# A change to a kernel

A Trainium2 kernel in raw Bass. Each change is traced through the code before it is run; then its result is given, and at the end why.

## The inputs

From the reference program:

~~~python
D_MODEL = 1024
BATCH = 1
SEQ = 1024
DEPTH = 2
N_EVEN = (DEPTH + 1) // 2
N_ODD = DEPTH // 2
MLA_HEADS = 8
MLA_NOPE = 64
MLA_ROPE = 32
MLA_V = 64
MLA_Q_RANK = 256
MLA_KV_RANK = 128
MLA_COLS = MLA_Q_RANK + MLA_KV_RANK + MLA_ROPE
MLA_SCALE = (MLA_NOPE + MLA_ROPE) ** -0.5
Q_BLOCK = 128
GDN_HEADS = 8
GDN_DK = 64
GDN_DV = 64
GDN_CONV = 4
GDN_CHUNK = 64
GDN_QKV = GDN_HEADS * (2 * GDN_DK + GDN_DV)
GDN_COLS = GDN_QKV + 2 * GDN_HEADS + GDN_HEADS * GDN_DV
HY_IN = MLA_COLS + GDN_COLS
HY_MIX = MLA_HEADS * MLA_V + GDN_HEADS * GDN_DV
RET_HEADS = 8
RET_DK = D_MODEL // RET_HEADS
RET_DV = 2 * D_MODEL // RET_HEADS
RET_CHUNK = 128
RET_IN = RET_HEADS * (2 * RET_DK + 2 * RET_DV)
RET_MIX = RET_HEADS * RET_DV
N_GROUPS = 4
EXPERTS_PER_GROUP = 8
N_EXPERTS = N_GROUPS * EXPERTS_PER_GROUP
TOP_K_IN_GROUP = 2
EXPERT_FF = 512
MOE_BLOCK = 128
ROPE_BASE = 10000.0
LN_EPS = 1e-5
RMS_EPS = 1e-6
DEEPNORM_ALPHA = (2.0 * DEPTH) ** 0.25
N_MOD = 6
~~~

The reference program's inputs, by name, type and shape:

~~~text
x: float32 [1, 1024, 1024]
c: float32 [1, 1024]
positions: int32 [1, 1024]
ada_w: float32 [2, 1024, 6144]
ada_b: float32 [2, 6144]
ln_mix_g: float32 [2, 1024]
ln_mix_b: float32 [2, 1024]
ln_ffn_g: float32 [2, 1024]
ln_ffn_b: float32 [2, 1024]
hy_w_in: float32 [1, 1024, 2480]
mla_q_norm: float32 [1, 256]
mla_w_uq: float32 [1, 256, 768]
mla_kv_norm: float32 [1, 128]
mla_w_ukv: float32 [1, 128, 1024]
gdn_conv_w: float32 [1, 4, 1536]
gdn_a_log: float32 [1, 8]
gdn_dt_bias: float32 [1, 8]
gdn_norm: float32 [1, 64]
hy_w_out: float32 [1, 1024, 1024]
ret_w_in: float32 [1, 1024, 6144]
ret_gn_g: float32 [1, 2048]
ret_gn_b: float32 [1, 2048]
ret_w_out: float32 [1, 2048, 1024]
moe_w_group: float32 [2, 1024, 4]
moe_b_group: float32 [2, 4]
moe_w_expert: float32 [2, 1024, 32]
moe_b_expert: float32 [2, 32]
moe_w_gate: float32 [2, 32, 1024, 512]
moe_w_up: float32 [2, 32, 1024, 512]
moe_w_down: float32 [2, 32, 512, 1024]
~~~

## The kernel

This version passes the check below. Parts that the changes do not touch are left out, as marked.

~~~python
import math
from contextlib import ExitStack
import numpy as np
import concourse.bass as bass
from concourse import mybir
from concourse.alu_op_type import AluOpType as ALU
P = 128
D = 1024
T = 1024
NT = T // P
KD = D // P
DEPTH = 2
NMOD = 6
# ... lines 14 to 17 left out
HEADS = 8
QR, KVR, ROPE, NOPE, VD = 256, 128, 32, 64, 64
QD = NOPE + ROPE
MLA_COLS = QR + KVR + ROPE
MLA_SCALE = QD ** -0.5
GD = 64
# ... lines 24 to 27 left out
RDK, RDV = 128, 256
RET_MIX = HEADS * RDV
NG, EPG = 4, 8
NE = NG * EPG
FF = 512
PAIRS = 2 * T
NBLK = PAIRS // P + NE
QUAD = 4
NFREQ = RDK // 2
NVEC = DEPTH * NMOD
FIRST = 2
# ... lines 39 to 43 left out
class Chain:
    def __init__(self, eng, sem, base=0):
        self.eng, self.sem, self.base, self.n = eng, sem, base, 0
# ... lines 47 to 52 left out
class Program:
    def __init__(self, nc, io):
        self.nc, self.io = nc, io
        self.keep = ExitStack()
        self.stages, self.left, self.cleared = 0, [], []
    def sb(self, ctx, name, shape, dt=F32):
        return ctx.enter_context(self.nc.sbuf_tensor(name, shape, dt))
    def ps(self, ctx, name, shape, dt=F32):
        return ctx.enter_context(self.nc.psum_tensor(name, shape, dt))
    def sems(self, ctx, tag, *names):
        while self.cleared and self.cleared[0][0] < self.stages:
            for h in self.cleared.pop(0)[1]:
                self.nc.release_semaphore(h)
# ... lines 66 to 71 stand in the diff
            self.nc.clear_and_free_semaphores(list(self.left))
            self.cleared.append((self.stages, [self.nc.alloc_semaphore(f"cleared_{n}", num=n) for n in nums]))
            self.left.clear()
    def stage(self, ctx):
# ... lines 76 to 79 left out
        return ctx.enter_context(self.nc.Block())
def ada_panel(io, v, kk):
    layer, m = v // NMOD, v % NMOD
    return io["ada_w"][layer, kk * P:(kk + 1) * P, m * D:(m + 1) * D]
def constants(g, x):
    nc, io = g.nc, g.io
    k = g.keep
    g.ident = g.sb(k, "ident", [P, P])
    g.ones = g.sb(k, "ones", [P, P])
    g.upto = g.sb(k, "upto", [P, P])
    g.before = g.sb(k, "before", [P, P])
# ... lines 91 to 94 left out
    g.cols = g.sb(k, "cols", [P, P])
    g.convw = g.sb(k, "convw", [P, CONV, CT])
    g.mod = g.sb(k, "mod", [P, DEPTH, NMOD, KD])
# ... lines 98 to 100 left out
    with ExitStack() as ctx:
        rows = g.sb(ctx, "rows", [P, P])
# ... lines 103 to 107 left out
        turn = g.sb(ctx, "turn", [P, NT, NFREQ])
# ... lines 109 to 117 left out
        w_in = g.sems(ctx, "c", *[f"w_in{i}" for i in range(FIRST * KD)])
        block = g.stage(ctx)
# ... lines 120 to 178 left out
        def _(dve):
# ... lines 180 to 213 left out
            dve.tensor_tensor(mod_flat[:, 0:FIRST * KD], pm[:, 0:FIRST * KD], g.cols[:, 0:FIRST * KD], ALU.add)\
                .then_inc(added, 1)
            dve.wait_ge(added, 1)
            dve.tensor_scalar(g.mod[:, 0, 1, :], g.mod[:, 0, 1, :], 1.0, None, ALU.add).then_inc(added, 1)
        @block.scalar
        def _(act):
            act.wait_ge(colsok, 1)
            act.activation(g.cact[:, :], g.cols[:, NV:NV + KD], ACT.Silu).then_inc(cactok, 1)
            for n, table in enumerate((g.sin, g.cos)):
                act.wait_ge(rope_arg, n + 1)
# ... lines 224 to 282 stand in the diff
    def __init__(self, g, ctx):
        sb = lambda name, shape: g.sb(ctx, "gd_" + name, shape)
        self.qkvT = sb("qkvT", [P, CT, T])
        self.beta = sb("beta", [P, NT, HEADS])
        self.gcol = sb("gcol", [P, NT, HEADS])
        self.ek = sb("ek", [P, NT, HEADS])
        self.egs = sb("egs", [P, NT, HEADS // 2])
        self.rows_dram = g.nc.dram_tensor("gd_rows", [NT * HEADS, P], F32).ap()
        self.inv_dram = [[g.nc.dram_tensor(f"gd_inv{k}{u}", [P, HEADS * 64], F32).ap() for u in range(2)] for k in range(2)]
        self.low_dram = [g.nc.dram_tensor(f"gd_low{u}", [64, 256], F32).ap() for u in range(2)]
def gdn_convolve(g, o, d):
    nc, io = g.nc, g.io
    w_dram = io["hy_w_in"][0].rearrange("(k p) n -> p k n", p=P)
    H = HEADS
    NQK = 2 * H * GD // P
    with ExitStack() as ctx:
# ... lines 299 to 301 left out
        rn = [g.sb(ctx, f"gc_rn{u}", [P, T]) for u in range(2)]
# ... lines 303 to 309 left out
        rows = g.sb(ctx, "gc_rows", [NT * H, P])
# ... lines 311 to 319 left out
        w_in = g.sems(ctx, "gc", "w_in0", "w_in1")
        block = g.stage(ctx)
# ... lines 322 to 385 left out
        def _(dve):
# ... lines 387 to 406 left out
            def conv(m):
# ... lines 408 to 414 left out
                for back in range(1, CONV):
                    ins = dve.scalar_tensor_tensor(out=a[:, back:], in0=x[:, 0:T - back],
# ... lines 417 to 475 left out
def hybrid_inputs(g, o):
    nc, io = g.nc, g.io
    w_dram = io["hy_w_in"][0].rearrange("(k p) n -> p k n", p=P)
# ... lines 479 to 483 left out
    with ExitStack() as ctx:
# ... lines 485 to 508 left out
        block = g.stage(ctx)
# ... lines 510 to 530 left out
        def _(pe):
            def mod_columns(v):
# ... lines 533 to 536 left out
                if v % NMOD in (3, 4):
                    i = v // NMOD * 2 + v % NMOD - 3
                    pe.wait_ge(b_in, 16 * DEPTH)
                    for n in range(KD):
                        at = ffn_at + i * KD + n
# ... lines 542 to 583 left out
            for t in range(NT):
# ... lines 585 to 592 left out
                for c0, c1 in ((0, 480), (480, 768)):
                    at = 0 if c0 == 0 else 512
# ... lines 595 to 690 left out
    nc, io = g.nc, g.io
    NB = T // P
# ... lines 693 to 709 left out
        pt = [g.ps(ctx, f"at_pt{u}", [P, 512]) for u in range(2)]
        po = [g.ps(ctx, f"at_po{u}", [P, 512]) for u in range(2)]
        (w_in, krok, staged, kd, qd, kok, qok, scored, maxed, probs, turned, pTok, pv, topd, invd, normed, oTd, oTok) = g.sems(
            ctx, "at", "w_in", "krok", "staged", "kd", "qd", "kok", "qok", "scored", "maxed", "probs", "turned", "pTok",
            "pv", "topd", "invd", "normed", "oTd", "oTok")
        block = g.stage(ctx)
        PAIR = HEADS // 2
        @block.sync
        def _(sp):
            sp.dma_start(wk_all[:, :, :], io["mla_w_ukv"][0].rearrange("p (h n) -> p h n", h=HEADS)[:, :, 0:NOPE])\
                .then_inc(w_in, 16)
# ... lines 721 to 833 left out
def delta_rule(g, o, d):
    nc = g.nc
    H, C, B = HEADS, P, 16
    W = H * GD
    with ExitStack() as ctx:
        sb = lambda name, shape, dt=F32: g.sb(ctx, "dr_" + name, shape, dt)
# ... lines 840 to 844 left out
        LT, AT = ring("LT", 3, [P, H, C]), ring("AT", 3, [P, H, C])
        kdec, v = ring("kdec", 4, [P, H, GD]), ring("v", 3, [P, H, GD])
        U, X, XT = ring("U", 2, [64, B, B]), ring("X", 2, [64, B, B]), ring("XT", 2, [64, B, B])
# ... lines 848 to 861 left out
        S = dict(zip(names, g.sems(ctx, "dr", *names)))
        grow_in, h_in, low_out, u_in, inv_out, inv_in = (
            g.sems(ctx, "dr", f"{n}0", f"{n}1") for n in ("grow_in", "h_in", "low_out", "u_in", "inv_out", "inv_in"))
        block = g.stage(ctx)
# ... lines 866 to 1206 left out
        def _(dve):
# ... lines 1208 to 1238 left out
            def key_products(b):
# ... lines 1240 to 1245 left out
                for i in range(2):
                    for m in range(H // 2):
                        h = 2 * m + i
                        ins = dve.scalar_tensor_tensor(out=LT[b % 3][:, h, :], in0=bank[4 + i][:, m * C:(m + 1) * C],
# ... lines 1250 to 1252 left out
            def carried(r):
                wait("kvm", r + 1)
                for m in range(H // 2):
                    ins = dve.scalar_tensor_tensor(out=state[:, m, :], in0=state[:, m, :], scalar=d.egs[:, r, m:m + 1],
# ... lines 1257 to 1276 left out
            def differences(c):
                dve.wait_ge(grow_in[c % 2], 16 * (c // 2 + 1))
                for h in range(H):
                    ins = dve.scalar_tensor_tensor(out=dec[c % 2][:, h, :], in0=dec[c % 2][:, h, :],
# ... lines 1281 to 1308 left out
class Hybrid:
    def __init__(self, g, ctx):
        self.mixT = g.sb(ctx, "mixT0", [P, KD, T])
        self.ab = g.sb(ctx, "gdn_ab", [P, NT, 2 * HEADS])
        self.gate = g.sb(ctx, "gdn_gate", [P, NT, HEADS * GD])
    def attention_inputs(self, g, ctx):
        self.latT = g.sb(ctx, "latT", [P, 3, T])
        self.krT = g.sb(ctx, "krT", [ROPE, T])
# ... lines 1317 to 1324 stand in the diff
        sb = lambda name, shape: g.sb(ctx, f"{tag}_{name}", shape)
        self.gate_b = sb("gate_b", [P, D])
        self.gain_b = sb("gain_b", [P, D])
        self.bias_b = sb("bias_b", [P, D])
        self.diag = sb("diag", [P, KD, P])
        self.x = [sb(f"x{i}", [P, D]) for i in range(self.NX)]
        self.z = [sb(f"z{i}", [P, D]) for i in range(self.NZ)]
        self.stats = sb("stats", [P, NT, 2, 6])
# ... lines 1333 to 1341 stand in the diff
    def load_x(self, sp, t):
        if t >= self.NX:
            sp.wait_ge(self.S["zsum"], t - self.NX + 1)
        sp.dma_start(self.x[t % self.NX][:, :], self.x_dram[t * P:(t + 1) * P, :])\
# ... lines 1346 to 1352 stand in the diff
                self.load_x(sp, t)
            if t == 1:
# ... lines 1355 to 1361 stand in the diff
                .then_inc(self.S["diagd"], 1)
    def gate_rows(self, pe, banks):
        pe.wait_ge(self.S["diagd"], KD)
        for half in range(2):
            mm = pe.matmul(banks[:, half * 512:(half + 1) * 512], self.g.ones[:, :],
                           self.diag[:, 4 * half:4 * half + 4, :], start=True, stop=True)
        mm.then_inc(self.S["gated"], 1)
    def gate_copy(self, act, banks):
# ... lines 1370 to 1389 stand in the diff
        dve.scalar_tensor_tensor(out=z[:, :], in0=self.x[t % self.NX][:, :], scalar=ALPHA, in1=z[:, :], op0=ALU.mult,
                                 op1=ALU.add).then_inc(S["zsum"], 1)
        dve.wait_ge(S["zsum"], t + 1)
        for half in range(2):
            dve.bn_stats(self.stats[:, t, half, :], z[:, half * 512:(half + 1) * 512]).then_inc(S["stat"], 1)
        dve.wait_ge(S["stat"], 2 * t + 2)
        dve.bn_aggr(self.mv[:, t, :], self.stats[:, t, :, :].rearrange("p a b -> p (a b)")).then_inc(S["moments"], 1)
        dve.wait_ge(S["moments"], 2 * t + 1)
        dve.tensor_scalar(self.rstd[:, t:t + 1], self.mv[:, t, 1:2], LN_EPS, None, ALU.add).then_inc(S["moments"], 1)
    def inverse_root(self, dve, t):
        S, r = self.S, self.rstd[:, t:t + 1]
        dve.wait_ge(S["rooted"], t + 1)
        dve.reciprocal(r, r).then_inc(S["rstdd"], 1)
        dve.wait_ge(S["rstdd"], t + 1)
        dve.scalar_tensor_tensor(out=self.nmr[:, t:t + 1], in0=self.mv[:, t, 0:1], scalar=-1.0, in1=r,
                                 op0=ALU.mult, op1=ALU.mult).then_inc(S["nmrd"], 1)
    def apply_gain(self, dve, t):
        S, z = self.S, self.z[t % self.NZ]
        if t == 0:
            dve.wait_ge(S["rows"], 32)
        dve.wait_ge(S["normed"], t + 1)
# ... lines 1411 to 1425 stand in the diff
            pool.wait_ge(S["rows"], 32)
        pool.wait_ge(S["gained"], t + 1)
        pool.tensor_tensor(z[:, :], z[:, :], self.bias_b[:, :], ALU.add).then_inc(S["done"], 1)
# ... lines 1429 to 1435 stand in the diff
        w_in = g.sems(ctx, tag, *[f"w_in{i}" for i in range(nk // 4)])
        block = g.stage(ctx)
        wr = w.rearrange("(k p) n -> p k n", p=P)
        @block.sync
        def _(sp):
            for c in range(nk // 4):
                sp.dma_start(ws[:, 4 * c:4 * c + 4, :], wr[:, 4 * c:4 * c + 4, :]).then_inc(w_in[c], 16)
            rn.traffic(sp)
        @block.tensor
        def _(pe):
            rn.gate_rows(pe, py[2])
            for t in range(NT):
                if t == 2:
                    pe.wait_ge(rn.S["gatec"], 1)
                if t >= 3:
                    pe.wait_ge(rn.S["zmul"], t - 2)
                for kk in range(nk):
                    for half in range(2):
                        if t == 0 and half == 0 and kk % 4 == 0:
                            pe.wait_ge(w_in[kk // 4], 16)
# ... lines 1456 to 1461 stand in the diff
            rn.vector(dve, proj, py)
        @block.scalar
        def _(act):
            rn.gate_copy(act, py[2])
            rn.scalar(act)
        @block.gpsimd
# ... lines 1468 to 1474 stand in the diff
    QK = 2 * RDK
    W = QK + 2 * RDV
# ... lines 1477 to 1483 stand in the diff
        place = sb("place", [P, 1])
        rate = sb("rate", [P, 2, HEADS])
        decay = sb("decay", [P, 2, HEADS])
        chunk_decay = sb("chunk_decay", [P, HEADS])
        qk = [sb(f"qk{i}", [P, 2, RDK]) for i in range(2)]
        tmp = [sb(f"tmp{i}", [P, 2, HK]) for i in range(2)]
        qkr = [sb(f"qkr{i}", [P, 2, RDK]) for i in range(4)]
        v = [sb(f"v{i}", [P, RDV]) for i in range(4)]
        gate = [sb(f"gate{i}", [P, RDV]) for i in range(4)]
# ... lines 1493 to 1495 left out
        z = [sb(f"z{i}", [P, RDV]) for i in range(4)]
        stats = [sb(f"stats{i}", [P, 6]) for i in range(2)]
        mv = [sb(f"mv{i}", [P, 2]) for i in range(2)]
        rstd = [sb(f"rstd{i}", [P, 1]) for i in range(2)]
        p_qkv = [g.ps(ctx, f"ret_pqkv{i}", [P, 512]) for i in range(2)]
        p_gate = [g.ps(ctx, f"ret_pgate{i}", [P, 512]) for i in range(2)]
        p_turn = g.ps(ctx, "ret_pturn", [P, 512])
        p_scores = g.ps(ctx, "ret_pscores", [P, 512])
        p_out = g.ps(ctx, "ret_pout", [P, 512])
        p_back = g.ps(ctx, "ret_pback", [P, 512])
# ... lines 1506 to 1530 stand in the diff
            for h in range(HEADS):
                pool.memset(rate[:, 0, h:h + 1], lg[h]).then_inc(S["placed"], 1)
                pool.memset(rate[:, 1, h:h + 1], -lg[h]).then_inc(S["placed"], 1)
                pool.memset(chunk_decay[:, h:h + 1], math.exp(RDK * lg[h])).then_inc(S["placed"], 1)
            pool.wait_ge(S["rows"], 32)
            for s in range(STEPS):
                h, zb = s // NT, z[s % 4][:, :]
                pool.wait_ge(S["norms"], after(s))
                pool.tensor_tensor(zb, zb, gain[:, h, :], ALU.mult).then_inc(S["gained"], 1)
                pool.wait_ge(S["gained"], 3 * s + 1)
                pool.tensor_tensor(zb, zb, bias[:, h, :], ALU.add).then_inc(S["gained"], 1)
                pool.wait_ge(S["gained"], 3 * s + 2)
                pool.tensor_tensor(zb, zb, gate[s % 4][:, :], ALU.mult).then_inc(S["gained"], 1)
        @block.tensor
        def _(pe):
# ... lines 1546 to 1561 left out
            def turn(s):
# ... lines 1563 to 1601 left out
        def _(act):
# ... lines 1603 to 1609 left out
            def take(s):
                h, b = s // NT, s % 4
                act.wait_ge(S["qkv"], after(s))
                act.wait_ge(S["roped"], max(6 * (s - 1), 0))
                act.wait_ge(S["out"], before(s - 3))
                act.copy(v[b][:, :], p_qkv[s % 2][:, QK:512])
                for i in range(2):
                    ins = act.activation(qk[s % 2][:, i, :], p_qkv[s % 2][:, i * RDK:(i + 1) * RDK], ACT.Copy,
                                         scale=decay[:, i, h:h + 1])
                ins.then_inc(S["taken"], 1)
# ... lines 1620 to 1651 left out
        def _(dve):
# ... lines 1653 to 1659 left out
            def rope(s):
# ... lines 1661 to 1666 left out
                x1, x2 = x[:, :, 0:HK], x[:, :, HK:RDK]
# ... lines 1668 to 1705 left out
class Routing:
    def __init__(self, g, ctx, tag):
        self.weight = g.sb(ctx, f"{tag}_weight", [P, NT, 2])
        self.gate = g.sb(ctx, f"{tag}_gate", [P, D // 2])
        self.dest = g.sb(ctx, f"{tag}_dest", [P, 2, NBLK], I32)
        self.token = g.sb(ctx, f"{tag}_token", [P, NBLK + QUAD], I32)
        self.full = g.sb(ctx, f"{tag}_full", [1, NBLK], I32)
        self.expert = g.sb(ctx, f"{tag}_expert", [1, NBLK], I32)
        self.used = g.sb(ctx, f"{tag}_used", [1, 2], I32)
def route(g, tag, r, layer, ew):
    nc, io = g.nc, g.io
    NR = NG + NE
    BIG = 99.0
    with ExitStack() as ctx:
        sb = lambda name, shape, dt=F32: g.sb(ctx, f"{tag}_{name}", shape, dt)
        w = sb("w", [P, KD, NR])
        bias = sb("bias", [P, NR])
# ... lines 1723 to 1731 left out
        gm, gs, gi, m1, m2, i1, i2, ex, tw = (sb(n, [P, NT]) for n in "gm gs gi m1 m2 i1 i2 ex tw".split())
# ... lines 1733 to 1736 left out
        C = sb("C", [P, NT, NE])
# ... lines 1738 to 1746 left out
        B = [sb(f"B{i}", [P, NBLK]) for i in range(2)]
        NX = NBLK - NE
        be = sb("be", [1, NX, NE])
# ... lines 1750 to 1757 left out
        S = dict(zip(names, g.sems(ctx, tag, *names)))
        block = g.stage(ctx)
        @block.sync
        def _(sp):
            sp.dma_start(bias[:, 0:NG], io["moe_b_group"][layer].partition_broadcast(P)).then_inc(S["b_in"], 16)
            sp.dma_start(bias[:, NG:NR], io["moe_b_expert"][layer].partition_broadcast(P)).then_inc(S["b_in"], 16)
            with nc.allow_non_contiguous_dma(reason="the group logits' weights, 16 bytes a row"):
                sp.dma_start(w[:, :, 0:NG], io["moe_w_group"][layer].rearrange("(k p) n -> p k n", p=P))\
                    .then_inc(S["w_in"], 16)
                sp.dma_start(w[:, :, NG:NR], io["moe_w_expert"][layer].rearrange("(k p) n -> p k n", p=P))\
                    .then_inc(S["w_in"], 16)
            ew.first_loads(sp)
        @block.gpsimd
        def _(pool):
            pool.iota(iota_i[:, :], [[1, P]], base=0, channel_multiplier=0).then_inc(S["iotas"], 1)
            pool.iota(tok_i[:, :], [[P, NT]], base=1, channel_multiplier=1).then_inc(S["iotas"], 1)
            pool.tensor_tensor(diag[:, :, :], bc(g.ident[:, :].unsqueeze(1), [P, KD, P]),
                               bc(g.mod[:, layer, 5, :].unsqueeze(2), [P, KD, P]), ALU.mult).then_inc(S["diagd"], 1)
# ... lines 1776 to 1804 left out
        def _(act):
            act.wait_ge(S["grp"], 1)
            act.activation(t4[:, :, :], t4[:, :, :], ACT.Exp).then_inc(S["gexp"], 1)
            act.wait_ge(S["diff"], 1)
            act.activation(ex[:, :], ex[:, :], ACT.Exp).then_inc(S["dexp"], 1)
            act.wait_ge(S["gated"], 1)
            act.copy(r.gate[:, :], pgate[:, :]).then_inc(S["gatec"], 1)
# ... lines 1812 to 1924 left out
class ExpertWeights:
    AHEAD = 3
    def __init__(self, g, ctx, tag, layer):
        io = g.io
        self.g, self.ctx, self.tag = g, ctx, tag
        self.gu = [g.sb(ctx, f"{tag}_gu{u}", [P, 2, KD, FF]) for u in range(self.AHEAD)]
        self.d = [g.sb(ctx, f"{tag}_d{u}", [P, FF // P, D]) for u in range(2)]
        self.gu_in = g.sems(ctx, tag, *[f"gu_in{u}" for u in range(QUAD)])
        self.d_in = g.sems(ctx, tag, "d_in0", "d_in1")
        self.gate_w = io["moe_w_gate"][layer].rearrange("e (p k) f -> e p k f", p=P)
        self.up_w = io["moe_w_up"][layer].rearrange("e (p k) f -> e p k f", p=P)
        self.down_w = io["moe_w_down"][layer].rearrange("e (h p j) n -> e h p j n", p=P, j=2)
# ... lines 1937 to 1946 left out
    def first_loads(self, sp):
        self.load_gu(sp, 0, 0)
        self.load_gu(sp, 1, 1)
        self.load_d(sp, 0, 0)
        self.load_gu(sp, 2, 2)
def experts(g, tag, r, ew, x_dram, y_dram, layer):
    nc, io = g.nc, g.io
# ... lines 1954 to 1957 left out
    shift, scale = g.ffn_mod[:, layer, 0, :], g.ffn_mod[:, layer, 1, :]
    ew.last_slot()
    with ExitStack() as ctx:
        sb = lambda name, shape, dt=F32: g.sb(ctx, f"{tag}_{name}", shape, dt)
# ... lines 1962 to 1974 left out
        S = dict(zip(names, g.sems(ctx, tag, *names)))
        pairs = {n: g.sems(ctx, tag, n + "0", n + "1") for n in "idxd didxd x_in stored".split()}
        block = g.stage(ctx)
# ... lines 1978 to 2055 left out
        def _(pe):
            def turn(m, u):
# ... lines 2058 to 2100 left out
            def gates(m, u, second):
# ... lines 2102 to 2139 left out
        def _(act):
            def take(m, u):
                reach(act, S["xt_a"], m * QUAD + (u + 1))
                reach(act, S["gu_a"], m * QUAD + (u - 1))
                reach(act, S["gu_b"], m * QUAD + (u - 1))
                for j in range(4):
                    ins = act.activation(xT[u % 2][:, j, :], px[0][:, j * P:(j + 1) * P], ACT.Identity,
                                         bias=shift[:, j:j + 1], scale=scale[:, j:j + 1])
                ins.then_inc(S["xa"], 1)
# ... lines 2149 to 2168 left out
        def _(dve):
            def take(m, u):
                reach(dve, S["xt_b"], m * QUAD + (u + 1))
                reach(dve, S["gu_a"], m * QUAD + (u - 1))
                reach(dve, S["gu_b"], m * QUAD + (u - 1))
                for j in range(4):
                    ins = dve.tensor_scalar(xT[u % 2][:, 4 + j, :], px[1][:, j * P:(j + 1) * P], scale[:, 4 + j:5 + j],
                                            shift[:, 4 + j:5 + j], ALU.mult, ALU.add)
                ins.then_inc(S["xd"], 1)
# ... lines 2178 to 2202 left out
            with dve.Fori(1, quads_used(dve)) as m:
                for u in range(QUAD):
                    back = (m, u - 1) if u else (m - 1, QUAD - 1)
                    hid_copy(*back)
                    take(*((m, u + 1) if u < QUAD - 1 else (m + 1, 0)))
                    hidden(m, u)
                    half_copy(*back)
# ... lines 2210 to 2216 stand in the diff
        sb = lambda name, shape: g.sb(ctx, f"{tag}_{name}", shape)
        gain_b, bias_b = sb("gain_b", [P, D]), sb("bias_b", [P, D])
        x = [sb(f"x{b}", [P, D]) for b in range(NR)]
        rows = [[sb(f"r{k}_{b}", [P, D]) for b in range(NR)] for k in range(2)]
        z = [sb(f"z{b}", [P, D]) for b in range(NR)]
        weights = sb("weights", [P, NT, 2, P])
        alpha = sb("alpha", [P, P])
# ... lines 2224 to 2229 stand in the diff
        stored = g.sems(ctx, tag, *[f"stored{b}" for b in range(NR)])
        block = g.stage(ctx)
        @block.sync
        def _(sp):
            for t in range(NT):
                if t >= NR:
                    sp.wait_ge(S["summed"], t - NR + 1)
                for k in range(2):
                    sp.dma_start(rows[k][t % NR][:, :], y_dram[k * T + t * P:k * T + (t + 1) * P, :])\
                        .then_inc(r_in[t % NR], 16)
                sp.dma_start(x[t % NR][:, :], x_dram[t * P:(t + 1) * P, :]).then_inc(r_in[t % NR], 16)
# ... lines 2241 to 2246 stand in the diff
            for t in range(NT):
                pe.wait_ge(r_in[t % NR], 48 * (t // NR + 1))
                if t >= NB:
                    pe.wait_ge(S["normed"], t - NB + 1)
                for half in range(2):
                    cols = slice(half * 512, (half + 1) * 512)
                    for k in range(2):
# ... lines 2254 to 2259 stand in the diff
            for t in range(NT):
# ... lines 2261 to 2267 stand in the diff
                    for half in range(2):
                        dve.bn_stats(stats[:, t, half, :], py[t % NB][:, half * 512:(half + 1) * 512]).then_inc(S["stat"], 1)
                    dve.wait_ge(S["stat"], 2 * t + 2)
                    dve.bn_aggr(mv[:, t, :], stats[:, t, :, :].rearrange("p a b -> p (a b)")).then_inc(S["moments"], 1)
                    dve.wait_ge(S["moments"], 2 * t + 1)
                    dve.tensor_scalar(rstd[:, t:t + 1], mv[:, t, 1:2], LN_EPS, None, ALU.add).then_inc(S["moments"], 1)
                if 0 <= n - 1 < NT:
                    t = n - 1
                    root = rstd[:, t:t + 1]
                    dve.wait_ge(S["rooted"], t + 1)
                    dve.reciprocal(root, root).then_inc(S["rstdd"], 1)
                    dve.wait_ge(S["rstdd"], t + 1)
                    dve.scalar_tensor_tensor(out=nmr[:, t:t + 1], in0=mv[:, t, 0:1], scalar=-1.0, in1=root,
                                             op0=ALU.mult, op1=ALU.mult).then_inc(S["nmrd"], 1)
                if 0 <= n - 2 < NT:
                    t = n - 2
                    if t == 0:
# ... lines 2285 to 2303 stand in the diff
            for t in range(NT):
                pool.wait_ge(S["gained"], t + 1)
                pool.tensor_tensor(z[t % NR][:, :], z[t % NR][:, :], bias_b[:, :], ALU.add).then_inc(S["done"], 1)
                pool.wait_ge(S["done"], t + 1)
# ... lines 2308 to 2349 stand in the diff
                o.attention_inputs(g, ctx)
                hybrid_inputs(g, o)
                attention(g, o)
# ... lines 2353 to 2365 stand in the diff
        "mla_q_norm", "mla_w_uq", "mla_kv_norm", "mla_w_ukv", "gdn_conv_w", "gdn_a_log", "gdn_dt_bias", "gdn_norm",
        "hy_w_out", "ret_w_in", "ret_gn_g", "ret_gn_b", "ret_w_out", "moe_w_group", "moe_b_group", "moe_w_expert",
        "moe_b_expert", "moe_w_gate", "moe_w_up", "moe_w_down"]
def kernel(**inputs):
# ... lines 2370 to 2374 left out
    arrays, io = {}, {}
    for name in _INS:
        a = _np.ascontiguousarray(inputs[name])
        arrays[f"in_{name}_dram"] = a
        io[name] = nc.dram_tensor(f"in_{name}_dram", a.shape, _mybir.dt.from_np(a.dtype), kind="ExternalInput").ap()
# ... lines 2380 to 2383 left out
~~~

## The check

Each version is built for the chip and then run in the instruction-level simulator with its race detector on. The run must end, and the outputs must be finite and agree with the reference within bounds. A version can fail by a data race, a semaphore race, a deadlock, NaN or inf, wrong values, a read of memory that it has not written, or a refusal by the build. The simulator fills memory that was never written with NaN and refuses most reads of bytes that still belong to an earlier tile.

## Change 1, to the kernel above

~~~diff
--- before.py
+++ after.py
@@ -66,6 +66,8 @@
         got = [self.nc.alloc_semaphore(f"{tag}_{n}") for n in names]
         ctx.callback(self.left.extend, got)
         return got
+    def columns(self, t):
+        return self.hT[:, :, t * P:(t + 1) * P]
     def clear_left(self):
         nums = [h.num for h in self.left]
         if nums:
@@ -224,59 +226,50 @@
                 act.activation(table[:, :, :], table[:, :, :], ACT.Sin).then_inc(ropes, 1)
     g.qnorm = g.cols[:, NV + KD:NV + KD + 2]
     g.kvnorm = g.cols[:, NV + KD + 2:NV + KD + 3]
-def modulate(g, tag, x_dram, layer, which):
+class Turn:
+    def __init__(self, g, ctx, tag, layer, which):
+        self.g = g
+        self.pt = [g.ps(ctx, f"{tag}_pt{i}", [P, 512]) for i in range(2)]
+        self.turned, self.act_out, self.dve_out = g.sems(ctx, tag, "turned", "act_out", "dve_out")
+        self.shift, self.scale = g.mod[:, layer, 3 * which, :], g.mod[:, layer, 3 * which + 1, :]
+    def tensor(self, pe, t, z):
+        for half, out in enumerate((self.act_out, self.dve_out)):
+            if t:
+                pe.wait_ge(out, t)
+            for j in range(4):
+                kk = 4 * half + j
+                mm = pe.transpose(self.pt[half][:, j * P:(j + 1) * P], z[:, kk * P:(kk + 1) * P], self.g.ident[:, :])
+            mm.then_inc(self.turned, 1)
+    def scalar(self, act, t, out):
+        act.wait_ge(self.turned, 2 * t + 1)
+        for kk in range(4):
+            ins = act.activation(out[:, kk, :], self.pt[0][:, kk * P:(kk + 1) * P], ACT.Identity,
+                                 bias=self.shift[:, kk:kk + 1], scale=self.scale[:, kk:kk + 1])
+        ins.then_inc(self.act_out, 1)
+    def vector(self, dve, t, out):
+        dve.wait_ge(self.turned, 2 * t + 2)
+        for kk in range(4, 8):
+            ins = dve.tensor_scalar(out[:, kk, :], self.pt[1][:, (kk - 4) * P:(kk - 3) * P],
+                                    self.scale[:, kk:kk + 1], self.shift[:, kk:kk + 1], ALU.mult, ALU.add)
+        ins.then_inc(self.dve_out, 1)
+def modulate(g, tag, layer, which):
     nc = g.nc
-    loaded = x_dram is None
-    NB = NT if loaded else 4
     with ExitStack() as ctx:
-        xin = g.xin if loaded else g.sb(ctx, f"{tag}_xin", [P, NB, D])
-        pt = [g.ps(ctx, f"{tag}_pt{i}", [P, 512]) for i in range(4)]
-        turned, *outs = g.sems(ctx, tag, "turned", "act_out", "dve_out")
-        x_in = g.sems(ctx, tag, *[f"x_in{i}" for i in range(4)])
+        tiles = [Turn(g, ctx, f"{tag}{i}", layer, which) for i in range(2)]
         block = g.stage(ctx)
-        shift, scale = g.mod[:, layer, 3 * which, :], g.mod[:, layer, 3 * which + 1, :]
-        @block.sync
-        def _(sp):
-            for t in range(0 if loaded else NT):
-                if t >= 4:
-                    sp.wait_ge(turned, 2 * (t - 4) + 2)
-                sp.dma_start(xin[:, t % 4, :], x_dram[t * P:(t + 1) * P, :]).then_inc(x_in[t % 4], 16)
         @block.tensor
         def _(pe):
+            pe.wait_ge(g.x_in, 16 * NT)
             for t in range(NT):
-                if loaded:
-                    pe.wait_ge(g.x_in, 16 * NT)
-                else:
-                    pe.wait_ge(x_in[t % 4], 16 * (t // 4 + 1))
-                for half in range(2):
-                    n = 2 * t + half
-                    if n >= 4:
-                        pe.wait_ge(outs[half], t - 1)
-                    for j in range(4):
-                        kk = 4 * half + j
-                        mm = pe.transpose(pt[n % 4][:, j * P:(j + 1) * P], xin[:, t % NB, kk * P:(kk + 1) * P],
-                                          g.ident[:, :])
-                    mm.then_inc(turned, 1)
-        def take(eng, half, out):
-            for t in range(NT):
-                n = 2 * t + half
-                eng.wait_ge(turned, n + 1)
-                for j in range(4):
-                    kk = 4 * half + j
-                    dst, src = g.hT[:, kk, t * P:(t + 1) * P], pt[n % 4][:, j * P:(j + 1) * P]
-                    if half == 0:
-                        ins = eng.activation(dst, src, ACT.Identity, bias=shift[:, kk:kk + 1],
-                                             scale=scale[:, kk:kk + 1])
-                    else:
-                        ins = eng.tensor_scalar(dst, src, scale[:, kk:kk + 1], shift[:, kk:kk + 1],
-                                                ALU.mult, ALU.add)
-                ins.then_inc(out, 1)
+                tiles[t % 2].tensor(pe, t // 2, g.xin[:, t, :])
         @block.scalar
         def _(act):
-            take(nc.scalar, 0, outs[0])
+            for t in range(NT):
+                tiles[t % 2].scalar(act, t // 2, g.columns(t))
         @block.vector
         def _(dve):
-            take(nc.vector, 1, outs[1])
+            for t in range(NT):
+                tiles[t % 2].vector(dve, t // 2, g.columns(t))
 def bc(ap, shape):
     return ap.to_broadcast(list(shape))
 class GatedDelta:
@@ -1317,8 +1310,8 @@
         self.v = g.sb(ctx, "mla_v", [P, NT, HEADS * VD])
         self.q = g.sb(ctx, "mla_q", [P, NT, HEADS, QD])
 class ResidualNorm:
-    NZ, NX = 5, 4
-    def __init__(self, g, ctx, tag, x_dram, out_dram, layer, gate, gain, bias):
+    def __init__(self, g, ctx, tag, x_dram, out_dram, layer, gate, gain, bias, NX, NZ, turn):
+        self.NX, self.NZ, self.turn = NX, NZ, turn
         self.g, self.x_dram, self.out_dram = g, x_dram, out_dram
         self.gain_row, self.bias_row = gain, bias
         self.gate = g.mod[:, layer, gate, :]
@@ -1333,9 +1326,10 @@
         self.mv = sb("mv", [P, NT, 2])
         self.rstd = sb("rstd", [P, NT])
         self.nmr = sb("nmr", [P, NT])
-        names = "rows diagd gated gatec zmul zsum stat moments rooted rstdd nmrd normed gained done stored".split()
+        names = "rows diagd gated gatec zmul zsum stat moments rooted rstdd nmrd normed gained done".split()
         self.S = dict(zip(names, g.sems(ctx, tag, *names)))
         self.x_in = g.sems(ctx, tag, *[f"x_in{i}" for i in range(self.NX)])
+        self.stored = g.sems(ctx, tag, *[f"stored{i}" for i in range(self.NZ)])
     def load_rows(self, sp):
         sp.dma_start(self.gain_b[:, :], self.gain_row.partition_broadcast(P)).then_inc(self.S["rows"], 16)
         sp.dma_start(self.bias_b[:, :], self.bias_row.partition_broadcast(P)).then_inc(self.S["rows"], 16)
@@ -1346,7 +1340,8 @@
             .then_inc(self.x_in[t % self.NX], 16)
     def store(self, sp, t):
         sp.wait_ge(self.S["done"], t + 1)
-        sp.dma_start(self.out_dram[t * P:(t + 1) * P, :], self.z[t % self.NZ][:, :]).then_inc(self.S["stored"], 16)
+        sp.dma_start(self.out_dram[t * P:(t + 1) * P, :], self.z[t % self.NZ][:, :])\
+            .then_inc(self.stored[t % self.NZ], 16)
     def traffic(self, sp):
         for t in range(NT + 3):
             if t < NT:
@@ -1355,7 +1350,8 @@
                 self.load_rows(sp)
             if t >= 3:
                 self.store(sp, t - 3)
-        sp.wait_ge(self.S["stored"], 16 * NT)
+        for i in range(self.NZ):
+            sp.wait_ge(self.stored[i], 16 * len(range(i, NT, self.NZ)))
     def gate_diag(self, dve):
         for kk in range(KD):
             dve.tensor_scalar(self.diag[:, kk, :], self.g.ident[:, :], self.gate[:, kk:kk + 1], None, ALU.mult)\
@@ -1370,20 +1366,21 @@
         act.wait_ge(self.S["gated"], 1)
         act.copy(self.gate_b[:, :], banks[:, :]).then_inc(self.S["gatec"], 1)
     def vector(self, dve, ready, y):
-        for t in range(NT + 2):
-            if t < NT:
-                dve.wait_ge(ready, t + 1)
-                self.sum_and_moments(dve, t, y[t % len(y)][:, :])
-            if 0 <= t - 1 < NT:
-                self.inverse_root(dve, t - 1)
-            if 0 <= t - 2 < NT:
-                self.apply_gain(dve, t - 2)
+        for t in range(NT):
+            dve.wait_ge(ready, t + 1)
+            self.sum_and_moments(dve, t, y[t % len(y)][:, :])
+            self.inverse_root(dve, t)
+            self.apply_gain(dve, t)
+            if t:
+                self.turn.vector(dve, t - 1, self.g.columns(t - 1))
+        self.turn.vector(dve, NT - 1, self.g.columns(NT - 1))
     def sum_and_moments(self, dve, t, y):
         S, z = self.S, self.z[t % self.NZ]
         if t == 0:
             dve.wait_ge(S["gatec"], 1)
         if t >= self.NZ:
-            dve.wait_ge(S["stored"], 16 * (t - self.NZ + 1))
+            dve.wait_ge(self.stored[t % self.NZ], 16 * (t // self.NZ))
+            dve.wait_ge(self.turn.turned, 2 * (t - self.NZ + 1))
         dve.tensor_tensor(z[:, :], y, self.gate_b[:, :], ALU.mult).then_inc(S["zmul"], 1)
         dve.wait_ge(S["zmul"], t + 1)
         dve.wait_ge(self.x_in[t % self.NX], 16 * (t // self.NX + 1))
@@ -1411,15 +1408,19 @@
         dve.tensor_tensor(z[:, :], z[:, :], self.gain_b[:, :], ALU.mult).then_inc(S["gained"], 1)
     def scalar(self, act):
         S = self.S
-        for t in range(NT + 1):
-            if t < NT:
-                act.wait_ge(S["moments"], 2 * t + 2)
-                act.activation(self.rstd[:, t:t + 1], self.rstd[:, t:t + 1], ACT.Sqrt).then_inc(S["rooted"], 1)
-            if t >= 1:
-                p, z = t - 1, self.z[(t - 1) % self.NZ]
-                act.wait_ge(S["nmrd"], p + 1)
-                act.activation(z[:, :], z[:, :], ACT.Identity, bias=self.nmr[:, p:p + 1],
-                               scale=self.rstd[:, p:p + 1]).then_inc(S["normed"], 1)
+        for t in range(NT):
+            z = self.z[t % self.NZ]
+            act.wait_ge(S["moments"], 2 * t + 2)
+            act.activation(self.rstd[:, t:t + 1], self.rstd[:, t:t + 1], ACT.Sqrt).then_inc(S["rooted"], 1)
+            act.wait_ge(S["nmrd"], t + 1)
+            act.activation(z[:, :], z[:, :], ACT.Identity, bias=self.nmr[:, t:t + 1],
+                           scale=self.rstd[:, t:t + 1]).then_inc(S["normed"], 1)
+            if t:
+                self.turn.scalar(act, t - 1, self.g.columns(t - 1))
+        self.turn.scalar(act, NT - 1, self.g.columns(NT - 1))
+    def tensor(self, pe, t):
+        pe.wait_ge(self.S["done"], t + 1)
+        self.turn.tensor(pe, t, self.z[t % self.NZ])
     def pool(self, pool, t):
         S, z = self.S, self.z[t % self.NZ]
         if t == 0:
@@ -1429,7 +1430,9 @@
 def mix_out(g, tag, mixT, nk, w, x_dram, out_dram, layer):
     nc, io = g.nc, g.io
     with ExitStack() as ctx:
-        rn = ResidualNorm(g, ctx, tag, x_dram, out_dram, layer, 2, io["ln_mix_g"][layer], io["ln_mix_b"][layer])
+        turn = Turn(g, ctx, f"{tag}t", layer, 1)
+        rn = ResidualNorm(g, ctx, tag, x_dram, out_dram, layer, 2, io["ln_mix_g"][layer], io["ln_mix_b"][layer],
+                          NX=16 // nk + 1, NZ=16 // nk + 2, turn=turn)
         ws = g.sb(ctx, f"{tag}_w", [P, nk, D])
         py = [g.ps(ctx, f"{tag}_py{i}", [P, D]) for i in range(3)]
         proj, = g.sems(ctx, tag, "proj")
@@ -1456,6 +1459,9 @@
                         mm = pe.matmul(py[t % 3][:, half * 512:(half + 1) * 512], mixT[:, kk, t * P:(t + 1) * P],
                                        ws[:, kk, half * 512:(half + 1) * 512], start=(kk == 0), stop=(kk == nk - 1))
                 mm.then_inc(proj, 1)
+                if t:
+                    rn.tensor(pe, t - 1)
+            rn.tensor(pe, NT - 1)
         @block.vector
         def _(dve):
             rn.gate_diag(dve)
@@ -1468,7 +1474,26 @@
         def _(pool):
             for t in range(NT):
                 rn.pool(pool, t)
-def retention(g, mixT):
+class RetentionWeights:
+    def __init__(self, g, ctx):
+        self.w = [ctx.enter_context(g.nc.sbuf_tensor(f"ret_w{u}", [P, KD, 2 * RDK + 2 * RDV], F32, side="right"))
+                  for u in range(2)]
+        self.w_in = g.sems(ctx, "ret", "w_in0", "w_in1")
+        w_dram = g.io["ret_w_in"][0].rearrange("(k p) n -> p k n", p=P)
+        self.parts = []
+        at = off = 0
+        for width in (RDK, RDK, RDV, RDV):
+            cols = w_dram[:, :, at:at + HEADS * width].rearrange("p k (h n) -> p k h n", n=width)
+            self.parts.append((off, width, cols))
+            at += HEADS * width
+            off += width
+    def load(self, sp, h):
+        for off, width, cols in self.parts:
+            sp.dma_start(self.w[h % 2][:, :, off:off + width], cols[:, :, h, :]).then_inc(self.w_in[h % 2], 16)
+    def first_loads(self, sp):
+        self.load(sp, 0)
+        self.load(sp, 1)
+def retention(g, mixT, rw):
     nc, io = g.nc, g.io
     STEPS = HEADS * NT
     HK = RDK // 2
@@ -1477,7 +1502,7 @@
     lg = [math.log(1.0 - 2.0 ** (-5.0 - h)) for h in range(HEADS)]
     with ExitStack() as ctx:
         sb = lambda name, shape, dt=F32: g.sb(ctx, f"ret_{name}", shape, dt)
-        w = [sb(f"w{u}", [P, KD, W]) for u in range(2)]
+        w, w_in = rw.w, rw.w_in
         gain = sb("gain", [P, HEADS, RDV])
         bias = sb("bias", [P, HEADS, RDV])
         place_i = sb("place_i", [P, 1], I32)
@@ -1506,25 +1531,14 @@
         names = ("rows placed rates exps qkv gates taken gated roped turned turnc scored masked out moments logs roots norms "
                  "gained back backc").split()
         S = dict(zip(names, g.sems(ctx, "ret", *names)))
-        w_in = g.sems(ctx, "ret", "w_in0", "w_in1")
         block = g.stage(ctx)
-        w_dram = io["ret_w_in"][0].rearrange("(k p) n -> p k n", p=P)
-        parts = []
-        at = off = 0
-        for width in (RDK, RDK, RDV, RDV):
-            cols = w_dram[:, :, at:at + HEADS * width].rearrange("p k (h n) -> p k h n", n=width)
-            parts.append((off, width, cols))
-            at += HEADS * width
-            off += width
         before = lambda s: max(s, 0)
         after = lambda s: s + 1
         @block.sync
         def _(sp):
-            for h in range(HEADS):
-                if h >= 2:
-                    sp.wait_ge(S["gates"], (h - 1) * NT)
-                for off, width, cols in parts:
-                    sp.dma_start(w[h % 2][:, :, off:off + width], cols[:, :, h, :]).then_inc(w_in[h % 2], 16)
+            for h in range(2, HEADS):
+                sp.wait_ge(S["gates"], (h - 1) * NT)
+                rw.load(sp, h)
         @block.gpsimd
         def _(pool):
             pool.iota(place_i[:, :], [[1, 1]], base=1, channel_multiplier=1).then_inc(S["placed"], 1)
@@ -2210,7 +2224,7 @@
             end = quad_last(dve)
             hid_copy(end, QUAD - 1)
             half_copy(end, QUAD - 1)
-def combine(g, tag, r, y_dram, x_dram, out_dram, layer):
+def combine(g, tag, r, y_dram, x_dram, out_dram, layer, ahead=None):
     nc, io = g.nc, g.io
     NR, NB = 4, 3
     with ExitStack() as ctx:
@@ -2224,6 +2238,7 @@
         stats = sb("stats", [P, NT, 2, 6])
         mv, rstd, nmr = sb("mv", [P, NT, 2]), sb("rstd", [P, NT]), sb("nmr", [P, NT])
         py = [g.ps(ctx, f"{tag}_py{i}", [P, D]) for i in range(NB)]
+        turn = Turn(g, ctx, f"{tag}t", layer + 1, 0) if ahead else None
         names = "vec_in weighed summed stat moments rooted rstdd nmrd normed gained done".split()
         S = dict(zip(names, g.sems(ctx, tag, *names)))
         r_in = g.sems(ctx, tag, *[f"r_in{b}" for b in range(NR)])
@@ -2241,6 +2256,8 @@
                 if t == 1:
                     sp.dma_start(gain_b[:, :], io["ln_ffn_g"][layer].partition_broadcast(P)).then_inc(S["vec_in"], 16)
                     sp.dma_start(bias_b[:, :], io["ln_ffn_b"][layer].partition_broadcast(P)).then_inc(S["vec_in"], 16)
+            if ahead:
+                ahead.first_loads(sp)
         @block.tensor
         def _(pe):
             pe.wait_ge(S["weighed"], 2 * NT + 1)
@@ -2254,6 +2271,13 @@
                         pe.matmul(py[t % NB][:, cols], weights[:, t, k, :], rows[k][t % NR][:, cols], start=(k == 0), stop=False)
                     mm = pe.matmul(py[t % NB][:, cols], alpha[:, :], x[t % NR][:, cols], start=False, stop=True)
                 mm.then_inc(S["summed"], 1)
+                if turn and t >= 3:
+                    pe.wait_ge(S["done"], t - 2)
+                    turn.tensor(pe, t - 3, z[(t - 3) % NR])
+            if turn:
+                for t in range(NT - 3, NT):
+                    pe.wait_ge(S["done"], t + 1)
+                    turn.tensor(pe, t, z[t % NR])
         @block.vector
         def _(dve):
             dve.tensor_scalar(alpha[:, :], g.ident[:, :], ALPHA, None, ALU.mult).then_inc(S["weighed"], 1)
@@ -2261,7 +2285,7 @@
                 for k in range(2):
                     dve.tensor_scalar(weights[:, t, k, :], g.ident[:, :], r.weight[:, t, k:k + 1], None, ALU.mult)\
                         .then_inc(S["weighed"], 1)
-            for n in range(NT + 2):
+            for n in range(NT + 3):
                 if n < NT:
                     t = n
                     dve.wait_ge(S["summed"], t + 1)
@@ -2285,19 +2309,25 @@
                         dve.wait_ge(S["vec_in"], 32)
                     dve.wait_ge(S["normed"], t + 1)
                     dve.tensor_tensor(z[t % NR][:, :], z[t % NR][:, :], gain_b[:, :], ALU.mult).then_inc(S["gained"], 1)
+                if turn and n >= 3:
+                    turn.vector(dve, n - 3, g.columns(n - 3))
         @block.scalar
         def _(act):
-            for n in range(NT + 1):
+            for n in range(NT + 3):
                 if n < NT:
                     act.wait_ge(S["moments"], 2 * n + 2)
                     act.activation(rstd[:, n:n + 1], rstd[:, n:n + 1], ACT.Sqrt).then_inc(S["rooted"], 1)
-                if n >= 1:
+                if 1 <= n <= NT:
                     t = n - 1
                     act.wait_ge(S["nmrd"], t + 1)
                     if t >= NR:
                         act.wait_ge(stored[t % NR], 16 * (t // NR))
+                        if turn:
+                            act.wait_ge(turn.turned, 2 * (t - NR + 1))
                     act.activation(z[t % NR][:, :], py[t % NB][:, :], ACT.Identity, bias=nmr[:, t:t + 1],
                                    scale=rstd[:, t:t + 1]).then_inc(S["normed"], 1)
+                if turn and n >= 3:
+                    turn.scalar(act, n - 3, g.columns(n - 3))
         @block.gpsimd
         def _(pool):
             pool.wait_ge(S["vec_in"], 32)
@@ -2308,42 +2338,36 @@
                 pool.dma_start(out_dram[t * P:(t + 1) * P, :], z[t % NR][:, :]).then_inc(stored[t % NR], 16)
             for b in range(NR):
                 pool.wait_ge(stored[b], 16 * (NT // NR))
-def moe(g, tag, x_dram, out_dram, layer):
+def moe(g, tag, x_dram, out_dram, layer, turned, following=None):
     with ExitStack() as ctx:
         r = Routing(g, ctx, tag)
         with ExitStack() as ectx:
             ew = ExpertWeights(g, ectx, f"{tag}w", layer)
-            with ExitStack() as hctx:
-                modulated(g, hctx, f"{tag}h")
-                modulate(g, f"{tag}m", x_dram, layer, 1)
-                route(g, f"{tag}r", r, layer, ew)
+            route(g, f"{tag}r", r, layer, ew)
+            turned.close()
             experts(g, f"{tag}e", r, ew, x_dram, g.y_dram, layer)
-        combine(g, f"{tag}c", r, g.y_dram, x_dram, out_dram, layer)
-def modulated(g, ctx, tag):
+        ahead = following() if following else None
+        combine(g, f"{tag}c", r, g.y_dram, x_dram, out_dram, layer, ahead)
+    return ahead
+def turned_rows(g, ctx, tag):
     g.hT = ctx.enter_context(g.nc.sbuf_tensor(f"hT_{tag}", [P, KD, T], F32, side="right"))
-def layer_1(g, x2, out):
-    nc, io = g.nc, g.io
-    x3 = nc.dram_tensor("x3", [T, D], F32).ap()
-    with ExitStack() as mixer:
-        mixT = g.sb(mixer, "mixT1", [P, RET_MIX // P, T])
-        with ExitStack() as hctx:
-            modulated(g, hctx, "mix1")
-            modulate(g, "m1", x2, 1, 0)
-            retention(g, mixT)
-        mix_out(g, "mo1", mixT, RET_MIX // P, io["ret_w_out"][0], x2, x3, 1)
-    moe(g, "f1", x3, out.rearrange("b s d -> (b s) d"), 1)
 def build(nc, io, out):
     g = Program(nc, io)
     x = io["x"].rearrange("b s d -> (b s) d")
+    x1, x2, x3 = (nc.dram_tensor(n, [T, D], F32).ap() for n in ("x1", "x2", "x3"))
     g.y_dram = nc.dram_tensor("expert_rows", [PAIRS, D], F32).ap()
+    mix0, ffn0, mix1, ffn1 = (ExitStack() for _ in range(4))
+    def retention_ahead():
+        turned_rows(g, mix1, "mix1")
+        return RetentionWeights(g, mix1)
     with g.keep:
-        hctx, xctx = ExitStack(), ExitStack()
-        modulated(g, hctx, "mix0")
+        xctx = ExitStack()
+        turned_rows(g, mix0, "mix0")
         g.xin = xctx.enter_context(nc.sbuf_tensor("m0_xin", [P, NT, D], F32, side="right"))
         g.x_in, = g.sems(xctx, "m0", "x_all")
         constants(g, x)
         with ExitStack() as mixer:
-            modulate(g, "m0", None, 0, 0)
+            modulate(g, "m0", 0, 0)
             xctx.close()
             o = Hybrid(g, mixer)
             with ExitStack() as ctx:
@@ -2353,13 +2377,18 @@
             with ExitStack() as ctx:
                 d = GatedDelta(g, ctx)
                 gdn_convolve(g, o, d)
-                hctx.close()
+                mix0.close()
                 delta_rule(g, o, d)
-            x1 = nc.dram_tensor("x1", [T, D], F32).ap()
+            turned_rows(g, ffn0, "ffn0")
             mix_out(g, "mo0", o.mixT, KD, io["hy_w_out"][0], x, x1, 0)
-        x2 = nc.dram_tensor("x2", [T, D], F32).ap()
-        moe(g, "f0", x1, x2, 0)
-        layer_1(g, x2, out)
+        ahead = moe(g, "f0", x1, x2, 0, ffn0, retention_ahead)
+        with ExitStack() as mixer:
+            mixT = g.sb(mixer, "mixT1", [P, RET_MIX // P, T])
+            retention(g, mixT, ahead)
+            mix1.close()
+            turned_rows(g, ffn1, "ffn1")
+            mix_out(g, "mo1", mixT, RET_MIX // P, io["ret_w_out"][0], x2, x3, 1)
+        moe(g, "f1", x3, out.rearrange("b s d -> (b s) d"), 1, ffn1)
     g.clear_left()
     nc.all_engine_barrier()
 _INS = ["x", "c", "positions", "ada_w", "ada_b", "ln_mix_g", "ln_mix_b", "ln_ffn_g", "ln_ffn_b", "hy_w_in",
~~~

### Trace

1. Hunks in order.
- `Program.columns(t)`: a view of `g.hT`.
- `Turn`: two one-bank `pt`, semaphores `turned`, `act_out`, `dve_out`. `modulate` uses two of them on `g.xin`, and its DRAM path goes.
- `ResidualNorm`: `NX`, `NZ` become arguments, `stored` becomes one semaphore per z slot, the vector and scalar loops lose their skew, and `turn` steps and `tensor` are added.
- `mix_out`: one `Turn`, NX = 16//nk+1, NZ = 16//nk+2, and PE transposes.
- `RetentionWeights`: two weight buffers on the right side, loads 0 and 1 split off. `retention` takes them.
- `combine`: `ahead`, a `Turn`, loops to NT+3.
- `moe`, `build`: new lifetimes for hT (mix0, ffn0, mix1, ffn1).

2. `modulate`, NT = 8. PE waits `g.x_in` for 128 once. Tiles 0, 2, 4, 6 use tiles[0] with local t 0..3. At local t = 1, half 0 waits `act_out` 1 before rewriting pt[0], and half 1 waits `dve_out` 1. ACT waits `turned` 2t+1 (1, 3, 5, 7) and DVE 2t+2 (2, 4, 6, 8). Those are the counts after half 0 and half 1. All increments come from PE, whose matmuls complete in program order by the Trainium skill's TensorE page. Four banks are used. It closes.

3. PSUM. `mix_out` has `py` 3 x [P,1024] fp32 = 6 banks, plus 2 for `pt`, total 8. `combine` has 6 + 2 = 8. The Trainium skill's PSUM page gives 8 banks per partition, so both fit exactly. ACT reads pt[0], DVE reads pt[1], and PE rewrites each only after its own out semaphore. Closed.

4. Can `mix_out` deadlock with NX = 2, NZ = 3 (nk = 16)? SP iteration 3: `load_x(3)` waits `zsum` 2, then store(0) waits `done` 1. DVE tile 3 waits `stored[0]` >= 16 and `turned` >= 2, then x_in[1] >= 32. Store(0) and load 3 need only tiles 0 and 1, which DVE has passed. The turn of tile 0 is in PE iteration 1. Tile 7: `stored[1]` >= 32 (stores 1 and 4), `turned` >= 10 (tiles 0..4), and x load 7 waits `zsum` 6. All lie behind DVE tile 7. The end waits count 3, 3, 2 stores for slots 0, 1, 2, times 16. No cycle here.

5. Same stage, nk = 8: NX = 3, NZ = 4. Tile 4 needs store(0), issued in SP iteration 3 after `load_x(3)` waits `zsum` 1, and x 4, which waits `zsum` 2. `load_rows` is issued in iteration 1, where `load_x(1)` has no wait, so `apply_gain(0)`, now ahead of tile 1, gets `rows` 32. Closed.

6. PE against ACT and DVE in `mix_out`. PE iteration 1: matmul 1, then `rn.tensor(0)` waits `done` 1. DVE tile 0 needs `gatec`, `proj` 1, x 0, `rooted` 1, `normed` 1, rows; ACT iteration 0 supplies root and norm without any turn. Pool gives `done` 1. DVE then does tile 1 and `turn.vector(0)`, waiting `turned` 2. PE iteration 5: `zmul` 3, matmul 5, `done` 5, then outs >= 4. Those outs are turn steps 0..3, the last of which ACT and DVE run in iteration 4; it waits on `turned` 7 and 8 from PE iteration 4. Last: `rn.tensor(7)` waits `done` 8 and outs 7, given by iteration 7's turn steps for tile 6. No cycle.

7. Hazard on z: DVE rewrites slot t % NZ after the store's own semaphore and after `turned` 2(t-NZ+1), which is both halves of tile t-NZ. Transposes read z only after Pool's `done`. Two stores on one semaphore are never in flight together, since the second depends on a DVE wait for the first. The DMA page's shared-semaphore warning is met.

8. `combine` with turn, NR = 4, NB = 3. PE iteration 3: `normed` 1, matmuls, `done` 1, turn of tile 0. Tile 0 gets `gained` in DVE n = 2. In n = 3 DVE takes stats of tile 3 (`summed` 4, incremented before the turn), then roots tile 2, gains tile 1, and waits `turned` 2. ACT n = 5 writes z[0] for tile 4 after `stored[0]` 16 and `turned` 2, matching tile 0. PE iteration 5 waits `normed` 3, from ACT n = 3. PE's turn of tile 2 wants outs 2, given in n = 4.

9. Tail of `combine`. PE turns tiles 5, 6, 7 after `done` 6, 7, 8. DVE n = 8 gains tile 6 before turn 5; n = 9 gains tile 7 before turn 6; n = 10 turns 7. ACT n = 8 norms tile 7, then turns 5. Without `ahead`, n = 9 and 10 add nothing on ACT, and n = 10 nothing on DVE, because the guards exclude them. Closed.

10. Who writes `g.hT` before its readers? `turned_rows(ffn0)` precedes `mix_out`; ACT writes kk 0..3 and DVE kk 4..7 for all eight t, and `route` reads afterwards. `following()` sets `g.hT` to mix1 before `combine`, and `retention` reads it. The modulation vectors are `g.mod` [0,3], [0,4] and [1,0], [1,1]. Could their writer now come later? No stage moved past one: the old readers came after `mix_out` and `combine`, whose printed bodies write no `g.mod`.

11. `RetentionWeights`: heads 0 and 1 are loaded at the end of `combine`'s SP stream, four DMAs per semaphore (64). `retention` reloads from h = 2 after `gates` (h-1)*8, the old rule and order, so the counts stay as they were. The semaphores belong to mix1 and reach `left` only at `mix1.close()`. The buffers are created after the experts stack closes and first written inside `combine`'s block. The stage holds the barrier; the existing `ew.first_loads` carries DMAs over a stage in the same manner, on semaphores kept open.

12. Space for mo1, in bytes per partition: mixT 65536, hT 32768, weights 65536, three rows 12288, diag 4096, x 8192, z 12288, stats 384, mv 64, rstd and nmr 64: 201216. The SBUF page gives about 208 KiB, so about 11,600 remain. Known constants: four [P,P] 2048, cols 512, convw 192, mod 384, sin and cos 4096 (8 x 64 x 4 each), cact 32, ffn_mod 128: 7392. That leaves about 4,200 for whatever else lines 91-94 and 98-100 declare, and those lines are left out. Nothing printed exceeds the room.

13. Space for combine f0: right side 32768 + 49152 = 81920. Left: rows, x and z 65536, gain and bias 8192, weights 8192, alpha 512, routing about 3 KB, constants about 7.4 KB. This is about 175 KB in all. Closed. Right-side order also holds: hT then w0, w1, closed in reverse by mix1, with ffn1 allocated after.

14. Weighing: no wait lacks its increment and no bank or slot is reused early. The riskiest new access is the rewrite of z while PE may still transpose it; `dve.wait_ge(self.turn.turned, 2 * (t - self.NZ + 1))`, and its counterpart on ACT in `combine`, close it. The remaining doubt is the roughly 4 KB of room in mo1. The forecast is a pass.

Verdict before the run: it passes the check (chance of passing: 87 in 100).

### Result

The version passed the check. It also gave the right result on a Trainium2 chip.

## Why change 1 passed

A near version failed with a semaphore race:

~~~text
SemaphoreRace: DVE (I-7259) waits for semaphore $133 mo0_stored >= 16, which can be met by SP (I-6907) (incremented it to 16) and also by SP (I-6919) (incremented it to 64): on hardware the wait may pass after either.
~~~

From that version to this one:

~~~diff
--- before.py
+++ after.py
@@ -1327,7 +1327,8 @@
         self.rstd = sb("rstd", [P, NT])
         self.nmr = sb("nmr", [P, NT])
-        names = "rows diagd gated gatec zmul zsum stat moments rooted rstdd nmrd normed gained done stored".split()
+        names = "rows diagd gated gatec zmul zsum stat moments rooted rstdd nmrd normed gained done".split()
         self.S = dict(zip(names, g.sems(ctx, tag, *names)))
         self.x_in = g.sems(ctx, tag, *[f"x_in{i}" for i in range(self.NX)])
+        self.stored = g.sems(ctx, tag, *[f"stored{i}" for i in range(self.NZ)])
     def load_rows(self, sp):
         sp.dma_start(self.gain_b[:, :], self.gain_row.partition_broadcast(P)).then_inc(self.S["rows"], 16)
@@ -1340,5 +1341,6 @@
     def store(self, sp, t):
         sp.wait_ge(self.S["done"], t + 1)
-        sp.dma_start(self.out_dram[t * P:(t + 1) * P, :], self.z[t % self.NZ][:, :]).then_inc(self.S["stored"], 16)
+        sp.dma_start(self.out_dram[t * P:(t + 1) * P, :], self.z[t % self.NZ][:, :])\
+            .then_inc(self.stored[t % self.NZ], 16)
     def traffic(self, sp):
         for t in range(NT + 3):
@@ -1349,5 +1351,6 @@
             if t >= 3:
                 self.store(sp, t - 3)
-        sp.wait_ge(self.S["stored"], 16 * NT)
+        for i in range(self.NZ):
+            sp.wait_ge(self.stored[i], 16 * len(range(i, NT, self.NZ)))
     def gate_diag(self, dve):
         for kk in range(KD):
@@ -1377,5 +1380,5 @@
             dve.wait_ge(S["gatec"], 1)
         if t >= self.NZ:
-            dve.wait_ge(S["stored"], 16 * (t - self.NZ + 1))
+            dve.wait_ge(self.stored[t % self.NZ], 16 * (t // self.NZ))
             dve.wait_ge(self.turn.turned, 2 * (t - self.NZ + 1))
         dve.tensor_tensor(z[:, :], y, self.gate_b[:, :], ALU.mult).then_inc(S["zmul"], 1)
~~~

The easiest place to break was the reuse of z slots in `mix_out`. For mo0, NZ = 16 // 8 + 2 = 4, so DVE tile 4 rewrites slot 0 and must know that store 0 has landed.

The near version waited for `stored` >= 16 on one semaphore shared by all stores. The new loop finishes tile 3 before tile 4, so `done` can reach 4 and SP can issue stores 0 to 3 before that wait passes. The message names increments to 16 and to 64, likely stores 0 and 3. The Trainium skill's DMA page states the deciding rule: DMAs in flight that share a semaphore can fill each other's count, so each slot needs its own.

`.then_inc(self.stored[t % self.NZ], 16)` supplies that. Store 4, next on slot 0, needs `done` 5, which lies behind DVE's own wait for 16 on that slot. `turned` separately protects the PE's read.

In the kernel before the change, NZ was 5 and `apply_gain` ran two tiles late, so store 3 could not precede the first wait. Stores 1 and 2 still could. The skew narrowed the overlap, and the printed message does not explain why the checker accepted it.

The trace in hindsight. Step 7 decided it: "Two stores on one semaphore are never in flight together", because the next store of a slot lies behind DVE's wait on that slot. The near version shows what happens without this. Step 4's counts recompute: `turned` 10 and `stored[1]` 32 at tile 7, and final counts 3, 3, 2. Step 12 recomputes to 201216 bytes, leaving about 11,600, or about 4,200 after 7392 of constants. It rested on left-out declarations, as did step 11 on the stage barrier; the passing build and run settle both for this version. Step 14 ranked the transpose hazard highest, though the store semaphore was the place where the near version actually failed.

To carry over. When a pipeline's skew or buffer count changes, recount how many DMAs can be in flight before each wait on their semaphore. If one that the wait does not count can be, and it is not ordered after those that the wait counts, give each buffer slot its own semaphore and check that the slot's next DMA lies behind the wait on it.
